# A change to a kernel

A Trainium2 kernel in raw Bass. Each change is traced through the code before it is run; then its result is given, and at the end why.

## The inputs

From the reference program:

~~~python
D_MODEL = 1024
BATCH = 1
SEQ = 1024
DEPTH = 1
DEC_BATCH = 8
DEC_SEQ = 1
PAST_LEN = 8192
PAGE_SIZE = 128
MIX_WIDTH = D_MODEL
LRU_WIDTH = (3 * MIX_WIDTH) // 8
LRU_HEADS = 6
LRU_HEAD_DIM = LRU_WIDTH // LRU_HEADS
CONV_WIDTH = 4
LRU_C = 8.0
MLSTM_WIDTH = (3 * MIX_WIDTH) // 8
MLSTM_HEADS = 4
MLSTM_HEAD_DIM = MLSTM_WIDTH // MLSTM_HEADS
MLSTM_CHUNK = 128
POOL_WIDTH = MIX_WIDTH - LRU_WIDTH - MLSTM_WIDTH
POOL_WINDOWS = (2, 4, 8, 16)
POOL_GROUPS = 4
POOL_GROUP_DIM = POOL_WIDTH // POOL_GROUPS
POOL_BUF = 15
D_FF = 4 * D_MODEL
EPS = 1e-6
IN_COLS = 2 * LRU_WIDTH + 4 * MLSTM_WIDTH + 2 * MLSTM_HEADS + POOL_WIDTH
kernel_name = "hybrid_rglru_mlstm_pool_decode_step"
~~~

The reference program's inputs, by name, type and shape:

~~~text
x_prompt: float32 [1, 1024, 1024]
x_sample: float32 [8, 1, 1024]
state_lru_h: float32 [1, 8, 384]
state_lru_conv: float32 [1, 8, 3, 384]
state_mlstm_C: float32 [1, 8, 4, 96, 96]
state_mlstm_n: float32 [1, 8, 4, 96]
state_mlstm_m: float32 [1, 8, 4]
state_pool: float32 [1, 8, 15, 256]
c_prompt: float32 [1, 1024]
c_sample: float32 [8, 1024]
norm1_g: float32 [1, 1024]
norm2_g: float32 [1, 1024]
w_ada: float32 [1, 1024, 6144]
b_ada: float32 [1, 6144]
w_in: float32 [1, 1024, 2568]
conv_w: float32 [1, 4, 384]
conv_b: float32 [1, 384]
lru_wa: float32 [1, 6, 64, 64]
lru_ba: float32 [1, 6, 64]
lru_wx: float32 [1, 6, 64, 64]
lru_bx: float32 [1, 6, 64]
lru_lam: float32 [1, 384]
mlstm_bi: float32 [1, 4]
mlstm_bf: float32 [1, 4]
mlstm_norm_g: float32 [1, 4, 96]
pool_w: float32 [1, 4, 64, 64]
pool_scale: float32 [1, 4, 64]
w_out: float32 [1, 1024, 1024]
w_ff1: float32 [1, 1024, 4096]
w_ff2: float32 [1, 4096, 1024]
final_g: float32 [1024]
~~~

## The kernel

This version passes the check below. Parts that the changes do not touch are left out, as marked.

~~~python
from contextlib import ExitStack
import numpy as np
import concourse.bass as bass
from concourse import mybir
ALU = mybir.AluOpType
ACT = mybir.ActivationFunctionType
AX_X = mybir.AxisListType.X
F32 = mybir.dt.float32
F32R = mybir.dt.float32r
P = 128
D = 1024
SEQ = 1024
DEC = 8
TOK = SEQ + DEC
CH = TOK // 3
NCH = 3
LAST = CH - DEC
KT = D // P
LRU_T = 3
ML_T = 3
POOL_T = 2
HEADS, HD = 4, 96
HV = HD + 1
# ... lines 24 to 28 left out
LC = 128
NLC = SEQ // LC
# ... lines 31 to 33 left out
NADA = 6 * KT
AH = KT // 2
NPAIR = NADA // 2
ADA_START = (0, 4, 1, 5, 2, 6, 3, 7)
ADA_FIRST = 2 * len(ADA_START)
N_MIX = 2 * LRU_T + 3 * ML_T + POOL_T
N_KQO = LRU_T + 3 * ML_T
N_OUT = KT
N_FF = FF_BLOCKS * 2 * KT
OUT_USES = 2 * KT
N_UNITS = N_MIX + OUT_USES + N_FF
RAW = 4
FUS = 4
# ... lines 47 to 53 left out
N_EARLY_W = 3
R0 = NADA - N_EARLY_W
# ... lines 56 to 63 left out
UNIT_KIND = [("k", 0), ("k", 1)] + [("xr", t) for t in range(3)] + [("k", 2)] + [("q", t) for t in range(3)] + \
# ... lines 65 to 67 left out
def unit_of(kind, t):
    return UNIT_KIND.index((kind, t))
def plan_mix():
    raws = [("ADA", i, h) for i in ADA_START for h in range(2)]
# ... lines 72 to 95 left out
    for kt in range(KT):
# ... lines 97 to 100 left out
    for kt in range(KT):
        p.append(("N", 2, kt))
        if kt in (4, 7):
# ... lines 104 to 107 left out
    after = {6: [("G1",)], 7: [("G2",)], 9: [("G3",)], 10: [("LRUC", 0)], 11: [("G4",)],
             12: [("LRUG", 0)], 13: [("LRUA", 0)], 14: [("LRUM", 0)], 15: [("LRUC", 1)],
             17: [("LRUG", 1)], 18: [("LRUA", 1)], 19: [("LRUM", 1)], 20: [("LRUC", 2)],
             22: [("LRUG", 2)], 23: [("LRUA", 2)], 24: [("LRUM", 2)], 25: [("SMA",)],
             26: [("TS",), ("LD", 0)]}
    o = 3 * N_KQO - 3 * ML_T
    for i, at in enumerate((1, 3, 5, 8, 10, 13, 16, 19)):
# ... lines 115 to 117 left out
    for at, steps in ((0, [("SMK",)]), (2, [("SMB", 0)]), (3, [("SMB", 1)]), (7, [("SMB", 2)]), (8, [("SMB", 3)]),
                      (9, [("LDO", 0)]), (10, [("SMC",), ("Y", 0)]), (12, [("Y", 1), ("POOLV", 0)]),
                      (14, [("YS",)]), (15, [("Y", 2), ("POOLV", 1)]), (16, [("Y", 3)]), (17, [("POOL", 0), ("POOLD",)]), (18, [("POOL", 1), ("Y", 4)]),
                      (19, [("Y", 5)]), (21, [("Y", 6)]), (22, [("Y", 7)])):
        after.setdefault(o + at, []).extend(steps)
    for u in range(2, N_MIX):
        for c in range(NCH):
# ... lines 125 to 127 left out
            elif u - 2 < len(pairs):
                p.append(refill(("ADA", pairs[u - 2], c - 1)))
            if c == 1 and u + 1 < N_MIX:
                p.append(refill(("W", u + 1)))
# ... lines 132 to 138 stand in the diff
def bank_uses(plan):
    count = {b: 0 for b in AUX}
    use = {}
    def add(key, bank):
        use[key] = (bank, count[bank])
        count[bank] += 1
    for s in plan:
# ... lines 146 to 154 left out
        elif k in ("G1", "G2", "G3", "G4", "Y", "YS"):
# ... lines 156 to 166 left out
        elif k == "AB":
            add(("A", s[1]), "X1")
            add(("B", s[1]), "X2")
# ... lines 170 to 180 stand in the diff
    return use
class Rise:
    def __init__(self, sem):
        self.sem, self.base, self.off = sem, 0, 0
    @property
    def at(self):
        return self.base + self.off
    def enter(self, i, per):
        self.before, self.per = self.at, per
# ... lines 190 to 195 left out
def plan_pieces(plan):
    out = []
    for s in plan:
        if s[0] == "N":
# ... lines 200 to 211 stand in the diff
    use = bank_uses(plan)
    pieces = plan_pieces(plan)
    full_at = {k: n for n, (k, _) in enumerate(pieces)}
    target = dict(pieces)
    P_MIX = len(pieces)
# ... lines 217 to 225 left out
    U_FF = N_MIX + OUT_USES
    SKEW = OUT_USES - N_OUT
# ... lines 228 to 233 left out
    with ExitStack() as ctx:
        SLOT = TOK * 4
# ... lines 236 to 240 left out
        def at(name, shape, off, dt=F32):
            return nc.alloc_sbuf_tensor_at(name, shape, dt, offset=off)
# ... lines 243 to 245 left out
        H_hi = new("H_hi", [P, KT, TOK], F32R)
        H_lo = new("H_lo", [P, KT, TOK], F32R)
# ... lines 248 to 250 left out
        RAWW = new("RAWW", [P, RAW, KT * P])
        W_hi = new("W_hi", [P, 2, KT * P], F32R)
        W_lo = new("W_lo", [P, 2, KT * P], F32R)
        rX = region(KT * SLOT)
        X = at("X", [P, KT, TOK], rX)
        slot = [rY + k * SLOT for k in range(2 * KT)]
        X0T = at("X0T", [P, KT, TOK], rY)
        WV_hi = at("WV_hi", [P, KT, VCOLS], slot[8], F32R)
        XR = [at(f"XR{t}", [P, SEQ + CONV - 1], slot[3 + t]) for t in range(3)]
# ... lines 260 to 265 stand in the diff
        INVS = at("INVS", [P, CH], rH + (5 + POOL_FIN) * SLOT)
        WR = [at(f"WR{u}", [P, KT * P], slot[12 + u]) for u in range(N_EARLY_W)]
        HS = [at(f"HS{t}", [P, TOK], slot[8 + t]) for t in range(3)]
        PA = [at(f"PA{j}", [P, TOK], slot[1 + j]) for j in range(2)]
        PB = [at(f"PB{j}", [P, TOK], slot[6 + j]) for j in range(2)]
# ... lines 271 to 283 left out
        NM, EX = inx("NM", [P, HEADS, LC]), inx("EX", [P, HEADS, LC])
        KW, CN = inx("KW", [P, HEADS, HD]), inx("CN", [HD, HEADS, HV])
        T1, NUM = inx("T1", [P, HEADS, HV]), inx("NUM", [P, HEADS, HV])
        HM = [inx(f"HM{b}", [P, HEADS, HD]) for b in range(4)]
        OT = inx("OT", [P, ML_T, LC])
        FU = new("FU", [P, FUS, 3 * LC])
        ST = [new(f"ST{b}", [P, TOK]) for b in range(2)]
        rN = region(14 * LC * 4)
        SQ, SS = at("SQ", [P, 2, CH], rN), at("SS", [P, TOK], rN + 2 * CH * 4)
        GT = at("GT", [P, 2, CH], rN)
# ... lines 294 to 302 left out
        SG = inx("SG", [P, 3 * ML_T, DEC])
        BDL = at("BDL", [P, 2 * LRU_T, P], slot[0])
        BDP = new("BDP", [P, POOL_T, P])
# ... lines 306 to 325 left out
        DB = [ctx.enter_context(nc.psum_tensor(f"D{c}", [P, 512], F32)) for c in range(NCH)]
        XB = {n: ctx.enter_context(nc.psum_tensor(n, [P, 512], F32)) for n in AUX}
# ... lines 328 to 333 left out
        def col(name, k=0, n=1, p0=0, p1=P):
            a = _COLS[name][0] + k
            return COLS[p0:p1, a:a + n]
# ... lines 337 to 348 left out
        def sem(name):
            return ctx.enter_context(nc.semaphore(name))
        d_full = [sem(f"dense{c}_full") for c in range(NCH)]
        d_free = [sem(f"dense{c}_free") for c in range(NCH)]
        x_full = {b: sem(f"{b}_full") for b in AUX}
        x_free = {b: sem(f"{b}_free") for b in AUX}
        raw_in = [sem(f"raw{r}_in") for r in range(RAW)]
        w_hi_ready, w_lo_ready = sem("w_hi_ready"), sem("w_lo_ready")
        full_ready = sem("full_ready")
        hi_ready, lo_ready = sem("hi_ready"), sem("lo_ready")
        sq_ready, ss_done = sem("sq_ready"), sem("ss_done")
# ... lines 360 to 384 left out
        ld_kqv = [sem(f"ld_kqv{b}") for b in range(2)]
# ... lines 386 to 395 left out
        fin_ready, out_done = sem("fin_ready"), sem("out_done")
# ... lines 397 to 428 left out
        def bank(key):
            return XB[use[key][0]]
        def wait_full(e, key):
            b, n = use[key]
            e.wait_ge(x_full[b], n + 1)
        def free(key):
            return x_free[use[key][0]]
        block = ctx.enter_context(nc.Block())
        @block.sync
        def _(sp):
# ... lines 439 to 461 left out
            for s in plan:
# ... lines 463 to 481 left out
                elif k == "D" and s[2] == NCH - 1:
                    u = s[1]
                    kind, t = UNIT_KIND[u]
# ... lines 485 to 546 left out
                    sp.dma_start(HS8[:], sy_d).then_inc(ld_y8, 16)
                elif k == "LDO":
# ... lines 549 to 556 stand in the diff
            wait_full(sp, ("A", NLC - 1))
            wait_full(sp, ("U", NLC - 1))
# ... lines 559 to 562 left out
            sp.dma_start(O["C_p"], CN[:]).then_inc(c_out, 16)
            sp.wait_ge(full_ready, full_at[("Y", NLC - 1)] + 1)
# ... lines 565 to 567 left out
            sp.dma_start(O["m_p"], MP[:]).then_inc(out_done, 16)
# ... lines 569 to 592 left out
            for kt in range(POOL_FIN, KT):
                sp.wait_ge(fin_ready, (NCH - 1) * KT + kt - POOL_FIN + 1)
                store(kt, NCH - 1)
                if kt in POOL_STORED:
                    sp.wait_ge(fin_pool, POOL_STORED.index(kt) + 1)
                    store(POOL_STORED.index(kt), NCH - 1)
            sp.wait_ge(s_out, 32)
            sp.wait_ge(out_done, 16 * (7 + NCH * KT))
        def piece_views(where, f):
            kind, kt, t0, n = where
            hi, lo = (Y_hi, Y_lo) if kind in ("Y", "Y3") else (H_hi, H_lo)
            if kind in ("Y3", "HS"):
                w = ML_T if kind == "Y3" else KT
                return hi[:, kt:kt + w, t0:t0 + n], lo[:, kt:kt + w, t0:t0 + n], \
                    FU[:, f, 0:w * n].rearrange("p (j t) -> p j t", j=w)
            return hi[:, kt, t0:t0 + n], lo[:, kt, t0:t0 + n], FU[:, f, 0:n]
# ... lines 609 to 617 stand in the diff
        def u_unit(j):
            return N_MIX - LRU_T - POOL_T + j
        def pool_windows(e, j, link):
            U, A, B = ST[u_unit(j) % 2], PA[j], PB[j]
# ... lines 622 to 634 left out
        def steps_of(paired=None):
# ... lines 636 to 642 left out
        def next_parts(paired):
            out = {}
# ... lines 645 to 651 stand in the diff
        FF_SLOT = [(P_FF + q) % FUS for q in range(PER)]
        @block.gpsimd
        def _(pool):
            def w_lo(u, raw, s, src=None):
                pool.wait_ge(w_hi_ready, u + 1)
                hi_v, lo_v = (WZ_hi[:], WZ_lo[:]) if s is None else (W_hi[:, s, :], W_lo[:, s, :])
                nc.gpsimd.tensor_tensor(lo_v, RAWW[:, raw, :] if src is None else src[:], hi_v.bitcast(F32),
                                        ALU.subtract).then_inc(w_lo_ready, 1)
            def lo(n, hi_v, lo_v, fu_v):
                pool.wait_ge(hi_ready, n + 1)
                nc.gpsimd.tensor_tensor(lo_v, fu_v, hi_v.bitcast(F32), ALU.subtract).then_inc(lo_ready, 1)
# ... lines 663 to 667 left out
            def add_square(n, c, s, square=None):
                pool.wait_ge(sq_ready, (n if square is None else square) + (N_SQ + 1))
                nc.gpsimd.tensor_tensor(SS[:, c * CH:(c + 1) * CH], SS[:, c * CH:(c + 1) * CH], SQ[:, s, :],
                                        ALU.add).then_inc(ss_done, 1)
                pool.wait_ge(ss_done, n + 1)
            nc.gpsimd.memset(SS[:], 0.0).then_inc(ss_zero, 1)
            for s in plan:
# ... lines 675 to 680 left out
                elif k == "N":
                    lo(full_at[s], *views(s))
# ... lines 683 to 695 stand in the diff
                        pool.wait_ge(d_free[c], u_unit(0) + 1)
                    pool_windows(nc.gpsimd, 0, link)
                    pool.wait_ge(u_kept, 1)
                    U = ST[u_unit(0) % 2]
                    for e, ((p0, p1), src) in enumerate(zip(HALVES, (PA[0], PB[0]))):
                        link(nc.gpsimd.tensor_scalar(src[p0:p1, 0:SEQ], src[p0:p1, 0:SEQ], col("inv_win", 0, 1, p0, p1), None, ALU.mult))
                        nc.gpsimd.tensor_tensor(U[p0:p1, 0:SEQ], src[p0:p1, 0:SEQ], U[p0:p1, 0:SEQ], ALU.subtract).then_inc(u_diff, 1)
# ... lines 703 to 705 left out
            def units(first, g, hidden=None, piece=None, square=None, paired=None):
                parts = next_parts(paired)
                for q, (j, c, _, _) in enumerate(steps_of(paired)):
                    if q in parts:
                        v = parts[q][0]
                        w_lo(g * RAW + (first + v), (first + v + R0) % RAW, (first + v) % 2)
                    if hidden is not None:
                        f = hidden * RAW + j
                        lo(piece + q, tile(Y_hi, f, c * CH, (c + 1) * CH),
                           tile(Y_lo, f, c * CH, (c + 1) * CH), FU[:, FF_SLOT[q], 0:CH])
                    if q == 5 and paired == 1:
                        w_lo(N_UNITS - 1, (N_UNITS - 1 + R0) % RAW, None)
                    if square is not None:
                        if paired != 1 or q < 6:
                            add_square(square + q, c, q % 2)
                        elif q % 2 == 0:
                            add_square(square + 6 + c, c, 0, square + q)
# ... lines 723 to 727 left out
            for k, (v, c, m) in enumerate(OUT_STEPS):
                u = N_MIX + v + 1
                if k == KT:
                    pool.wait_ge(w_lo_ready, u)
# ... lines 732 to 736 left out
            w_lo(U_FF + 1, (U_FF + 1 + R0) % RAW, (U_FF + 1) % 2)
            for c in range(1, NCH):
# ... lines 739 to 744 stand in the diff
                units(U_FF + KT, g)
            with pool.Fori(0, FF_BLOCKS - 2) as b:
# ... lines 747 to 759 left out
        def _(act):
# ... lines 761 to 765 left out
            def w_hi(u, raw, s, landed, bank=NCH - 1, uses=None, to=None):
                if raw is None:
# ... lines 768 to 774 stand in the diff
                    act.wait_ge(d_full[bank], n + 1)
                elif uses is not None:
                    act.wait_ge(d_full[bank], uses)
                nc.scalar.activation(W_hi[:, s, :] if to is None else to[:], WR[u][:] if raw is None else RAWW[:, raw, :],
                                     ACT.Copy).then_inc(w_hi_ready, 1)
            def hi(n, hi_v, fu_v):
                act.wait_ge(full_ready, n + 1)
                nc.scalar.activation(hi_v, fu_v, ACT.Copy).then_inc(hi_ready, 1)
            def hi_key(key):
                h, _, f = views(key)
                hi(full_at[key], h, f)
# ... lines 786 to 804 left out
            for s in plan:
                k = s[0]
                if k == "SQ":
                    _, c, part = s
# ... lines 809 to 814 left out
                elif k == "WV":
                    act.wait_ge(ld_wv, 16)
                    k0 = 2 * s[1]
# ... lines 818 to 837 left out
                elif k == "D":
                    _, u, c = s
# ... lines 840 to 842 left out
                    kind, t = UNIT_KIND[u]
# ... lines 844 to 895 left out
                elif k == "G3":
                    act.wait_ge(nm_ready, 1)
                    nc.scalar.activation(GR[:, R_INT, :], GR[:, R_M, :], ACT.Exp, bias=MPC[:], scale=-1.0).then_inc(int_ready, 1)
# ... lines 899 to 915 stand in the diff
                    nc.scalar.activation(SR[:, :, 2], SR[:, :, 3], ACT.Exp, scale=-1.0).then_inc(sma_e, 1)
# ... lines 917 to 922 stand in the diff
                    if q in parts:
                        w, last, use_of = parts[q]
                        w_hi(g * RAW + (first + w), (first + w + R0) % RAW, (first + w) % 2,
# ... lines 926 to 934 stand in the diff
                        w_hi(u, (u + R0) % RAW, None, 16 * ((u + R0) // RAW + 1), to=WZ_hi)
                    if square is not None:
                        act.wait_ge(d_free[bank], n)
                        if paired != 1 or q < 8:
                            act.wait_ge(ss_done, square + (q - 1))
                        elif q % 2 == 0:
                            act.wait_ge(ss_done, square + 6 + c)
                        else:
                            wait_full(act, ("SUM", c - 1))
                        nc.scalar.activation(SQ[:, q % 2, :], tile(X, g * RAW + j, c * CH, (c + 1) * CH), ACT.Square).then_inc(sq_ready, 1)
                    if between is not None and q >= 6:
                        between(q - 6)
            def out_done(v):
                k = OUT_LAST[v]
                return k % NCH, N_MIX + k // NCH + 1
            def highs(c, kts):
                for kt in kts:
                    hi_norm(*norm2_piece(c, kt), 3 * KT, kt)
# ... lines 953 to 956 left out
            for k, (v, c, m) in enumerate(OUT_STEPS):
                if c <= 1:
                    weights(N_MIX + v + 1)
                act.wait_ge(d_free[k % NCH], N_MIX + k // NCH + 1)
                if k >= 2:
                    act.wait_ge(ss_done, k - 1)
                nc.scalar.activation(SQ[:, k % 2, :], X[:, m, c * CH:(c + 1) * CH], ACT.Square).then_inc(sq_ready, 1)
                if k == KT:
                    mod_ready(act)
                    root(("NORM", 2, 0), 0)
                if k in OUT_NORM:
# ... lines 968 to 975 stand in the diff
                    c = SUM_AFTER.index(k)
                    wait_full(act, ("SUM", c))
                    nc.scalar.activation(RT[:, 0, c, :], bank(("SUM", c))[:, 0:3], ACT.Sqrt, bias=EPT[:], scale=1.0 / D
                                         ).then_inc(free(("SUM", c)), 1)
                if k == 3:
                    for kt in range(POOL_FIN):
                        nc.scalar.activation(XG[kt][:], X[:, kt, (NCH - 1) * CH:], ACT.Copy, scale=col("gf", kt)).then_inc(scaled, 1)
# ... lines 983 to 998 left out
        def _(dve):
# ... lines 1000 to 1005 left out
            def tell(ins, s, n):
                ins.then_inc(s, 1)
                dve.wait_ge(s, n)
            def slot_free(n):
                if not (isinstance(n, int) and n < FUS):
                    dve.wait_ge(lo_ready, n - (FUS - 1))
                return (n % FUS) if isinstance(n, int) else None
            def put_free(ins, key):
                tell(ins, free(key), use[key][1] + 1)
# ... lines 1015 to 1023 left out
            def modulation(key):
                j, (bk, n) = 2 * key[1], use[key]
                wait_full(dve, key)
                ps = XB[bk][:, 0:32].rearrange("p (e b) -> p e b", e=2)[:, :, 0:DEC + 1]
                put_free(V.tensor_tensor(MOD[:, j:j + 2, :], ps, wide(col("b_ada", j, 2), DEC + 1), ALU.add), key)
                if j // KT in (1, 4):
                    link(V.scalar_tensor_tensor(out=MOD[:, j:j + 2, :], in0=MOD[:, j:j + 2, :], scalar=1.0,
                                                in1=wide(col("g1" if j < 2 * KT else "g2", j % KT, 2), DEC + 1), op0=ALU.add, op1=ALU.mult))
            def normed(x, norm, kt, n, shift, scale):
                f = slot_free(n)
                c, inv = norm[-1], bank(norm)
                if kt < KT:
                    _, _, a, w = norm_target(c, kt)
                    one = V.scalar_tensor_tensor(out=FU[:, f, 0:w], in0=x[:, kt, a:a + w], scalar=MOD[:, scale + kt, 0:1],
                                                 in1=inv[:, 0:w], op0=ALU.mult, op1=ALU.mult)
                    if kt >= SHIFTED:
                        link(one)
                        one = V.tensor_scalar(FU[:, f, 0:w], FU[:, f, 0:w], MOD[:, shift + kt, 0:1], None, ALU.add)
                    one.then_inc(full_ready, 1)
                else:
                    v = FU[:, f, 0:KT * DEC].rearrange("p (k b) -> p k b", k=KT)
                    link(V.tensor_tensor(v, x[:, :, SEQ:], over(inv[:, LAST:CH], KT), ALU.mult))
                    link(V.tensor_tensor(v, v, MOD[:, scale:scale + KT, 1:], ALU.mult))
                    V.tensor_tensor(v, v, MOD[:, shift:shift + KT, 1:], ALU.add).then_inc(full_ready, 1)
            def inverse_root(norm, c):
                dve.wait_ge(root_ready, NORMS.index(norm) + 1)
                link(V.reciprocal(bank(norm)[:, 0:CH], SS[:, c * CH:(c + 1) * CH]))
# ... lines 1051 to 1062 left out
            for s in plan:
                k = s[0]
                if k == "SQ":
                    _, c, part = s
# ... lines 1067 to 1071 left out
                elif k == "NS":
                    inverse_root(s, s[1])
                elif k == "N":
                    normed(X0T, ("NS", s[1]), s[2], full_at[s], 0, KT)
# ... lines 1076 to 1083 stand in the diff
                    V.tensor_tensor(WV_lo[:, k0:k0 + 2, :], WV_raw[:, k0:k0 + 2, :], WV_hi[:, k0:k0 + 2, :].bitcast(F32), ALU.subtract).then_inc(wv_lo, 1)
                elif k == "V":
                    t = s[1]
# ... lines 1087 to 1164 left out
                elif k == "D" and UNIT_KIND[s[1]][0] == "gr":
                    _, u, c = s
                    t, n = UNIT_KIND[u][1], full_at[s]
                    dve.wait_ge(d_free[c], u + 1)
# ... lines 1169 to 1194 stand in the diff
                    put_free(V.tensor_tensor(T1[:], bank(B)[:, 0:HEADS * HV].rearrange("p (h v) -> p h v", h=HEADS),
# ... lines 1196 to 1233 stand in the diff
                    for c in range(NCH):
                        dve.wait_ge(d_free[c], u + 1)
                    U = ST[u % 2]
# ... lines 1237 to 1247 left out
                        pool_windows(V, 1, link)
                elif k == "POOLD":
                    U = ST[u_unit(1) % 2]
# ... lines 1251 to 1265 stand in the diff
                    link(V.tensor_tensor(SR[:, :, 1], SR[:, :, 1], SR[:, :, 3], ALU.subtract))
                    tell(V.tensor_tensor(SR[:, :, 0], GR[:, R_I, 0:DEC], SR[:, :, 3], ALU.subtract), sma_t, 1)
                elif k == "SMB":
# ... lines 1269 to 1307 left out
            def units(first, g, residual=None, hidden=None, piece=None, paired=None, between=None):
                for q, (j, c, bank, v) in enumerate(steps_of(paired)):
                    a, n = c * CH, g * RAW + (first - SKEW + v + 1)
                    if hidden is not None:
                        dve.wait_ge(d_free[bank], n)
                        slot_free(piece + q)
                        V.tensor_tensor(FU[:, FF_SLOT[q], 0:CH], GT[:, q % 2, :], GT[:, q % 2, :], ALU.mult).then_inc(full_ready, 1)
                        continue
                    gate, tiles = residual
                    add_residual(c, bank, n, tiles * RAW + j, tiles * RAW + (gate + j))
                    if between is not None and q >= 6:
                        between(q - 6)
# ... lines 1320 to 1328 stand in the diff
                    u = N_MIX + v + 1
                    dve.wait_ge(w_lo_ready, u)
                    dve.wait_ge(w_hi_ready, u + 1)
                    V.tensor_tensor(W_lo[:, u % 2, :], RAWW[:, (u + R0) % RAW, :], W_hi[:, u % 2, :].bitcast(F32),
                                    ALU.subtract).then_inc(w_lo_ready, 1)
                    dve.wait_ge(ld_xres[m], 16)
                add_residual(c, k % NCH, N_MIX + k // NCH + 1, m, 2 * KT + m)
                if k == KT + 1:
# ... lines 1337 to 1345 stand in the diff
                step.enter(g, 2 * RAW)
                units(U_FF + KT, g, residual=(5 * KT, g))
                step.leave(KT // RAW)
# ... lines 1349 to 1387 left out
        def _(pe):
            T = nc.tensor
            def take(key):
                b, n = use[key]
                if n:
                    pe.wait_ge(x_free[b], n)
                return XB[b]
            def done(ins, key):
                ins.then_inc(x_full[use[key][0]], 1)
# ... lines 1397 to 1408 left out
            def ada_turn(key):
# ... lines 1410 to 1412 left out
                for e in range(2):
                    one = T.matmul(ps[:, 16 * e:16 * e + DEC + 1], ADS[:, e * P:(e + 1) * P], SEL[:], start=True, stop=True)
                done(one, key)
            def sum_squares(key, c, added, upto):
# ... lines 1417 to 1430 stand in the diff
            pe.wait_ge(sel_ready, 1)
            pe.wait_ge(ones_ready, 7)
            for s in plan:
# ... lines 1434 to 1453 left out
                elif k == "D":
                    _, u, c = s
# ... lines 1456 to 1460 left out
                elif k == "DK":
                    _, u, c, k0, k1 = s
# ... lines 1463 to 1490 left out
                elif k == "LRUG":
                    t = s[1]
                    pe.wait_ge(xc_ready, t + 1)
                    pe.wait_ge(ld_bdl, 16)
                    for g in range(2):
                        for c in range(NCH):
# ... lines 1497 to 1503 stand in the diff
                            one = T.transpose(ps[0:DEC, j * P:(j + 1) * P], SG[:, w * ML_T + j, :], IDN[:])
                        done(one, ("TS", w))
                elif k == "S":
                    c = s[1]
                    b = c % 2
                    pe.wait_ge(ld_kqv[b], 16 * 3 * (c // 2 + 1))
# ... lines 1510 to 1551 left out
                elif k == "YS":
                    pe.wait_ge(ld_y8, 16)
                    ps = take(s)
                    for j in range(ML_T):
# ... lines 1556 to 1579 stand in the diff
            def ff2(b, u, p, pairs):
                with pe.Fori(*pairs) as g:
                    units(u, b * KT + g, Y_hi, Y_lo, lambda c: b * (2 * PER) + (p + NCH * (KT - 1) + c + 1))
            for k, (v, c, m) in enumerate(OUT_STEPS):
                u = N_MIX + v
                if c <= 1:
                    pe.wait_ge(w_lo_ready, u + 1)
                pe.wait_ge(lo_ready, P_MIX)
                pe.wait_ge(d_free[k % NCH], N_MIX + k // NCH)
                dense(u % 2, c, Y_hi, Y_lo, k % NCH)
# ... lines 1590 to 1597 stand in the diff
                ff2(b, U_MID + KT, P_MID, (0, KT // 2))
            ff1(0, U_LAST, (0, KT // 2))
            ff2(0, U_LAST + KT, P_LAST, (0, KT // 2 - 1))
            def column_sums(c):
                pe.wait_ge(ss_done, N_SQ + NCH * (KT - 2) + c + 1)
# ... lines 1603 to 1614 left out
            for k in range(2 * NCH):
                j, c, bank_of, v = k % 2, k // 2, k % NCH, k // NCH
                if c == 0:
# ... lines 1618 to 1624 stand in the diff
                    dense(s, c, Y_hi, Y_lo, bank_of, KT // 2, KT)
                    spread(c - 1, ("NORM", 3, c - 1))
# ... lines 1627 to 1631 left out
def kernel(**inputs):
# ... lines 1633 to 1636 left out
    def units(w):
        k, n = w.shape
        return w.reshape(k // P, P, n // P, P).transpose(2, 1, 0, 3).reshape(n // P, P, (k // P) * P)
# ... lines 1640 to 1645 left out
    ff1 = units(a["w_ff1"][0])
# ... lines 1647 to 1709 left out
~~~

## The check

Each version is built for the chip and then run in the instruction-level simulator with its race detector on. The run must end, and the outputs must be finite and agree with the reference within bounds. A version can fail by a data race, a semaphore race, a deadlock, NaN or inf, wrong values, a read of memory that it has not written, or a refusal by the build. The simulator fills memory that was never written with NaN and refuses most reads of bytes that still belong to an earlier tile.

## Change 1, to the kernel above

~~~diff
--- before.py
+++ after.py
@@ -132,7 +132,15 @@
             p.extend(after.get(3 * u + c, []))
             if u - 2 < len(pairs):
                 p.append(("ADA", pairs[u - 2], c) if c < 2 else ("ADT", pairs[u - 2]))
-    return p, raws
+    split = {"S": ("EX", "S", "SX"), "AB": ("AB", "NU", "HN", "HM"), "U": ("U", "CN"), "Y": ("Y", "YD"), "YS": ("YS", "YSD"),
+             "TS": ("TS", "TSD"), "ADT": ("ADT", "ADM")}
+    out = []
+    for s in p:
+        if s[0] == "POOL":
+            out += [(k, s[1], c) for c in range(NCH) for k in ("POOL", "POOLY")]
+        else:
+            out += [(k, *s[1:]) for k in split.get(s[0], (s[0],))]
+    return out, raws
 AUX = ["X0", "X1", "X2", "X3", "X4"]
 def dense_use(u, c):
     return ((2 * c + u) % NCH, (2 * c + u) // NCH) if u < 2 else (c, u)
@@ -170,11 +178,11 @@
         elif k == "U":
             add(s, "X0")
         elif k == "POOL":
-            for c in range(NCH):
-                add((*s, c), ("X1", "X2")[c % 2])
+            add(s, ("X1", "X2")[s[2] % 2])
     for n in (2, 3):
         for c in range(NCH):
             add(("NORM", n, c), ("X0", "X1", "X2")[c])
+    add(("FIRST",), "X3")
     for c in range(NCH):
         add(("SUM", c), "X4")
     add(("NORM", 3, NCH), "X3")
@@ -200,12 +208,12 @@
             out.append((s, norm_target(s[1], s[2])))
         elif s[0] == "D" and UNIT_KIND[s[1]][0] == "gr":
             out.append((s, ("Y", UNIT_KIND[s[1]][1], s[2] * CH, CH)))
-        elif s[0] == "Y":
-            out.append((s, ("Y3", LRU_T, s[1] * LC, LC)))
-        elif s[0] == "YS":
-            out.append((s, ("Y3", LRU_T, SEQ, DEC)))
-        elif s[0] == "POOL":
-            out += [((*s, c), ("Y", LRU_T + ML_T + s[1], c * CH, CH)) for c in range(NCH)]
+        elif s[0] == "YD":
+            out.append((("Y", s[1]), ("Y3", LRU_T, s[1] * LC, LC)))
+        elif s[0] == "YSD":
+            out.append((("YS",), ("Y3", LRU_T, SEQ, DEC)))
+        elif s[0] == "POOLY":
+            out.append((("POOL", *s[1:]), ("Y", LRU_T + ML_T + s[1], s[2] * CH, CH)))
     return out
 def build(nc, I, O):
     plan, raw_seq = plan_mix()
@@ -260,6 +268,7 @@
         XC, RG = at("XC", [P, TOK], slot[6]), at("RG", [P, TOK], slot[7])
         IG, AG, TH = at("IG", [P, TOK], slot[11]), at("AG", [P, TOK], slot[12]), at("TH", [P, TOK], slot[13])
         BT, MU = at("BT", [P, TOK], slot[14]), at("MU", [P, TOK], slot[15])
+        WX_hi, WX_lo = (at(f"WX_{n}", [P, KT * P], slot[KT - 1 + k * KT], F32R) for k, n in enumerate(("hi", "lo")))
         WZ_hi, WZ_lo = (at(f"WZ_{n}", [P, KT * P], rH + k * SLOT, F32R) for k, n in enumerate(("hi", "lo")))
         DG = [at(f"DG{c}", [P, 3, LC], rH + (2 + c) * SLOT) for c in range(NCH)]
         XG = [at(f"XG{j}", [P, CH], rH + (5 + j) * SLOT) for j in range(POOL_FIN)]
@@ -549,8 +558,8 @@
                     for i in range(2):
                         sp.wait_ge(st_stored[i], 16 * st_count(N_KQO, i))
                     load_o(0)
-                elif k == "Y" and s[1] < NLC - 1:
-                    sp.wait_ge(full_ready, full_at[s] + 1)
+                elif k == "YD" and s[1] < NLC - 1:
+                    sp.wait_ge(full_ready, full_at[("Y", s[1])] + 1)
                     load_o(s[1] + 1)
             def load_residual(m):
                 sp.dma_start(X[:, m, :], I["x"][m * P:(m + 1) * P, :]).then_inc(ld_xres[m], 16)
@@ -609,9 +618,11 @@
         def views(key):
             return piece_views(target[key], full_at[key] % FUS)
         def norm_pieces(c):
-            return range(KT + 1 if c == NCH - 1 else KT)
+            return [KT, *range(KT)] if c == NCH - 1 else list(range(KT))
+        def norm2_at(c, kt):
+            return P_MIX + c * KT + norm_pieces(c).index(kt)
         def norm2_piece(c, kt):
-            n = P_MIX + c * KT + kt
+            n = norm2_at(c, kt)
             return n, *piece_views(norm_target(c, kt), n % FUS)
         def norm_done(c):
             return (c + 1) * KT + (c == NCH - 1)
@@ -645,7 +656,7 @@
             for p in range(2):
                 if paired != p:
                     out[6 * p] = (2 * p + 1, NCH - 1, 2 * p - 1)
-                if p != 1 or paired != 1:
+                if (p, paired) not in ((0, 0), (1, 1)):
                     out[6 * p + 5 if p == paired else 6 * p + 3] = (2 * p + 2, 1 if p == paired else NCH - 1, 2 * p + (p == paired))
             return out
         OUT_NORM = {KT + 3 + i: range(i, i + 1) for i in range(KT)}
@@ -683,13 +694,14 @@
                 elif k == "D":
                     if s in full_at:
                         lo(full_at[s], *views(s))
-                elif k in ("Y", "YS"):
-                    if k == "Y" and s[1] == 0:
+                elif k in ("YD", "YSD"):
+                    if k == "YD" and s[1] == 0:
                         pool.wait_ge(s_out, 32)
-                    lo(full_at[s], *views(s))
-                elif k == "POOL":
-                    for c in range(NCH):
-                        lo(full_at[(*s, c)], *views((*s, c)))
+                    key = (k[:-1], *s[1:])
+                    lo(full_at[key], *views(key))
+                elif k == "POOLY":
+                    key = ("POOL", *s[1:])
+                    lo(full_at[key], *views(key))
                 elif s == ("POOLV", 0):
                     pool.wait_ge(h_ready, LRU_T)
                     for c in range(NCH):
@@ -739,6 +751,7 @@
                 lows(c, norm_pieces(c))
             clear()
             pool.wait_ge(ss_zero, 3)
+            pool.wait_ge(w_lo_ready, U_FF + 3)
             for g in range(KT // RAW):
                 units(U_FF, g, hidden=g, piece=g * PER + P_FF, paired=0 if g == 0 else None)
             with pool.Fori(0, KT // RAW) as g:
@@ -768,7 +781,7 @@
                     act.wait_ge(ld_w[u], 16)
                 else:
                     act.wait_ge(raw_in[raw], landed)
-                if to is not None:
+                if to is not None and uses is None:
                     pass
                 elif uses is None and u >= 2:
                     bank, n = dense_use(u - 2, NCH - 1)
@@ -899,17 +912,16 @@
                     nc.scalar.activation(GR[:, R_W, :], GR[:, R_A, :], ACT.Exp, bias=GR[:, R_NM, LC - 1:LC]).then_inc(ga, 1)
                     act.wait_ge(gv, 4)
                     nc.scalar.activation(GR[:, R_EM, :], GR[:, R_EM, :], ACT.Exp, scale=-1.0).then_inc(ga, 1)
-                elif k == "S":
+                elif k == "EX":
                     act.wait_ge(ex_ready, s[1] + 1)
                     nc.scalar.activation(EX[:], EX[:], ACT.Exp).then_inc(ex_exp, 1)
-                elif k == "AB":
+                elif k == "HN":
                     act.wait_ge(z_ready, s[1] + 1)
                     nc.scalar.activation(SM4[:, 5, :], SM4[:, 4, :], ACT.Sqrt, bias=EPT[:], scale=1.0 / HD).then_inc(z_root, 1)
-                elif k in ("Y", "YS"):
-                    hi_key(s)
-                elif k == "POOL":
-                    for c in range(NCH):
-                        hi_key((*s, c))
+                elif k in ("YD", "YSD"):
+                    hi_key((k[:-1], *s[1:]))
+                elif k == "POOLY":
+                    hi_key(("POOL", *s[1:]))
                 elif k == "SMA":
                     act.wait_ge(sma_t, 1)
                     nc.scalar.activation(SR[:, :, 0:2], SR[:, :, 0:2], ACT.Exp).then_inc(sma_e, 1)
@@ -917,6 +929,9 @@
                 elif k == "SMC":
                     act.wait_ge(smc_z, 1)
                     nc.scalar.activation(D32[:, 5:6], D32[:, 4:5], ACT.Sqrt, bias=EPT[0:DEC * HEADS, :], scale=1.0 / HD).then_inc(smc_root, 1)
+            def relu(q, bank, n):
+                act.wait_ge(d_full[bank], n)
+                nc.scalar.activation(GT[:, q % 2, :], DB[bank][:, 0:CH], ACT.Relu).then_inc(d_free[bank], 1)
             def units(first, g, hidden=None, piece=None, square=None, paired=None, between=None):
                 parts = next_parts(paired)
                 for q, (j, c, bank, v) in enumerate(steps_of(paired)):
@@ -926,9 +941,13 @@
                              g * 16 + 16 * ((first + w + R0) // RAW + 1), last, g * RAW + (first - SKEW + use_of + 1))
                     n = g * RAW + (first - SKEW + v + 1)
                     if hidden is not None:
-                        act.wait_ge(d_full[bank], n)
-                        act.wait_ge(full_ready, piece + (q - 1))
-                        nc.scalar.activation(GT[:, q % 2, :], DB[bank][:, 0:CH], ACT.Relu).then_inc(d_free[bank], 1)
+                        if paired != 0 or q > 1:
+                            act.wait_ge(full_ready, piece + (q - 1))
+                            if paired == 0 and q == 5:
+                                act.wait_ge(d_full[bank], n)
+                                nc.scalar.activation(GT[:, q % 2, :], XB["X3"][:, 0:CH], ACT.Relu).then_inc(d_free[bank], 1)
+                            else:
+                                relu(q, bank, n)
                         hi(piece + q, tile(Y_hi, hidden * RAW + j, c * CH, (c + 1) * CH), FU[:, FF_SLOT[q], 0:CH])
                     if q == 5 and paired == 1:
                         u = N_UNITS - 1
@@ -968,8 +987,15 @@
                     highs(0, OUT_NORM[k])
             root(("NORM", 2, 1), 1)
             weights(U_FF + 1)
-            highs(1, norm_pieces(1))
+            highs(1, (0, 1))
             root(("NORM", 2, 2), 2)
+            act.wait_ge(ss_done, NCH * KT)
+            highs(1, (2,))
+            relu(0, 0, U_FF - SKEW + 1)
+            highs(1, (3, 4))
+            relu(1, 1, U_FF - SKEW + 1)
+            w_hi(U_FF + 2, (U_FF + 2 + R0) % RAW, None, 16 * ((U_FF + 2 + R0) // RAW + 1), *out_done(OUT_USES - 1), to=WX_hi)
+            highs(1, (5, 6, 7))
             highs(2, norm_pieces(2))
             def last_roots(k):
                 if k in SUM_AFTER:
@@ -1076,8 +1102,8 @@
                     if s[2] == KT - 1:
                         dve.wait_ge(full_ready, full_at[s] + 1)
                         dve.sem_inc(free(("NS", s[1])), 1)
-                elif k == "ADT":
-                    modulation(s)
+                elif k == "ADM":
+                    modulation(("ADT", s[1]))
                 elif k == "WV":
                     k0 = 2 * s[1]
                     dve.wait_ge(wv_hi, s[1] + 1)
@@ -1169,26 +1195,31 @@
                     f = slot_free(n)
                     tell(V.tensor_tensor(FU[:, f, 0:CH], GT[:, (NCH * t + c) % 2, :], HS[t][:, c * CH:(c + 1) * CH], ALU.mult),
                          full_ready, n + 1)
-                elif k == "TS":
+                elif k == "TSD":
                     for w in range(2):
                         wait_full(dve, ("TS", w))
                         put_free(V.tensor_copy(QK8[:, w, :], bank(("TS", w))[0:DEC, 0:HEADS * HD]), ("TS", w))
-                elif k == "S":
+                elif k == "EX":
                     c = s[1]
-                    dve.wait_ge(ld_kqv[c % 2], 16 * 3 * (c // 2 + 1))
                     if c == 0:
                         tell(V.memset(CN[:], 0.0), cn_ready, 1)
                         dve.wait_ge(ld_dec, 16)
                         dve.wait_ge(ld_mask, 16)
+                    else:
+                        wait_full(dve, ("A", c - 1))
                     dve.wait_ge(ld_nm, 16 * (c + 1))
                     link(V.tensor_tensor(EX[:], NM[:], wide(colh(0, c), LC), ALU.add))
                     tell(V.tensor_tensor(EX[:], EX[:], over(MASK[:], HEADS), ALU.min), ex_ready, c + 1)
+                elif k == "SX":
+                    c = s[1]
+                    if c:
+                        wait_full(dve, ("U", c - 1))
                     wait_full(dve, ("KT", c))
                     put_free(V.tensor_tensor(KW[:], heads(bank(("KT", c))[:, 0:HEADS * HD]), wide(colh(1, c), HD), ALU.mult), ("KT", c))
                     dve.wait_ge(ex_exp, c + 1)
-                    wait_full(dve, s)
-                    put_free(V.tensor_tensor(EX[:], bank(s)[:, 0:HEADS * LC].rearrange("p (h t) -> p h t", h=HEADS), EX[:], ALU.mult), s)
-                elif k == "AB":
+                    wait_full(dve, ("S", c))
+                    put_free(V.tensor_tensor(EX[:], bank(("S", c))[:, 0:HEADS * LC].rearrange("p (h t) -> p h t", h=HEADS), EX[:], ALU.mult), ("S", c))
+                elif k == "NU":
                     c = s[1]
                     A, B = ("A", c), ("B", c)
                     wait_full(dve, B)
@@ -1196,38 +1227,44 @@
                                              wide(colh(2, c), HV), ALU.mult), B)
                     wait_full(dve, A)
                     put_free(V.tensor_tensor(NUM[:], bank(A)[:, 0:HEADS * HV].rearrange("p (h v) -> p h v", h=HEADS), T1[:], ALU.add), A)
+                elif k == "HN":
+                    c = s[1]
                     den = NUM[:, :, HD]
                     link(V.scalar_tensor_tensor(out=SM4[:, 0, :], in0=den, scalar=-1.0, in1=den, op0=ALU.mult, op1=ALU.max))
                     link(V.tensor_tensor(SM4[:, 1, :], SM4[:, 0, :], colh(3, c), ALU.max))
                     link(V.reciprocal(SM4[:, 2, :], SM4[:, 1, :]))
                     if c >= 4:
-                        dve.wait_ge(x_full["X3"], use[("Y", c - 4)][1] + 1)
+                        wait_full(dve, ("Y", c - 4))
                     link(V.tensor_tensor(HM[c % 4][:], NUM[:, :, 0:HD], wide(SM4[:, 2, :], HD), ALU.mult))
                     link(V.tensor_tensor(T1[:, :, 0:HD], HM[c % 4][:], HM[c % 4][:], ALU.mult))
                     tell(V.tensor_reduce(SM4[:, 4, :], T1[:, :, 0:HD], AX_X, ALU.add), z_ready, c + 1)
+                elif k == "HM":
+                    c = s[1]
                     dve.wait_ge(z_root, c + 1)
                     link(V.reciprocal(SM4[:, 6, :], SM4[:, 5, :]))
                     tell(V.tensor_tensor(HM[c % 4][:], HM[c % 4][:], wide(SM4[:, 6, :], HD), ALU.mult), hm_ready, c + 1)
-                elif k == "U":
-                    c = s[1]
+                elif k == "CN":
+                    c, key = s[1], ("U", s[1])
+                    wait_full(dve, ("B", c))
                     link(V.tensor_tensor(CN[:], CN[:], wide(DECB[:].rearrange("p (h c) -> p h c", c=NLC + 1)[:, :, c], HV), ALU.mult))
-                    wait_full(dve, s)
-                    put_free(V.tensor_tensor(CN[:], bank(s)[0:HD, 0:HEADS * HV].rearrange("p (h v) -> p h v", h=HEADS), CN[:], ALU.add), s)
-                elif k in ("Y", "YS"):
-                    n = full_at[s]
+                    wait_full(dve, key)
+                    put_free(V.tensor_tensor(CN[:], bank(key)[0:HD, 0:HEADS * HV].rearrange("p (h v) -> p h v", h=HEADS), CN[:], ALU.add), key)
+                elif k in ("YD", "YSD"):
+                    key = (k[:-1], *s[1:])
+                    n = full_at[key]
                     f = slot_free(n)
-                    wait_full(dve, s)
-                    if k == "Y":
+                    wait_full(dve, key)
+                    if k == "YD":
                         dve.wait_ge(ld_o, 16 * (s[1] + 1))
-                    w = LC if k == "Y" else DEC
+                    w = LC if k == "YD" else DEC
                     for j in range(ML_T):
-                        o = OT[:, j, :] if k == "Y" else SG[:, 2 * ML_T + j, :]
-                        one = V.scalar_tensor_tensor(out=FU[:, f, j * w:(j + 1) * w], in0=bank(s)[:, j * w:(j + 1) * w],
+                        o = OT[:, j, :] if k == "YD" else SG[:, 2 * ML_T + j, :]
+                        one = V.scalar_tensor_tensor(out=FU[:, f, j * w:(j + 1) * w], in0=bank(key)[:, j * w:(j + 1) * w],
                                                      scalar=col("ml_g", j), in1=o, op0=ALU.mult, op1=ALU.mult)
                         if j < ML_T - 1:
                             link(one)
                     tell(one, full_ready, n + 1)
-                    dve.sem_inc(free(s), 1)
+                    dve.sem_inc(free(key), 1)
                 elif k == "POOLV":
                     j = s[1]
                     u = N_MIX - LRU_T - POOL_T + j
@@ -1251,15 +1288,13 @@
                     for e, ((p0, p1), src) in enumerate(zip(HALVES, (PA[1], PB[1]))):
                         tell(V.scalar_tensor_tensor(out=U[p0:p1, 0:SEQ], in0=src[p0:p1, 0:SEQ], scalar=col("inv_win", 1, 1, p0, p1),
                                                     in1=U[p0:p1, 0:SEQ], op0=ALU.mult, op1=ALU.subtract), u1_diff, e + 1)
-                elif k == "POOL":
-                    j = s[1]
-                    for c in range(NCH):
-                        n = full_at[(*s, c)]
-                        f = slot_free(n)
-                        wait_full(dve, (*s, c))
-                        tell(V.tensor_scalar(FU[:, f, 0:CH], bank((*s, c))[:, 0:CH], col("pool_scale", j), None, ALU.mult),
-                             full_ready, n + 1)
-                        dve.sem_inc(free((*s, c)), 1)
+                elif k == "POOLY":
+                    key = ("POOL", *s[1:])
+                    n = full_at[key]
+                    f = slot_free(n)
+                    wait_full(dve, key)
+                    tell(V.tensor_scalar(FU[:, f, 0:CH], bank(key)[:, 0:CH], col("pool_scale", s[1]), None, ALU.mult), full_ready, n + 1)
+                    dve.sem_inc(free(key), 1)
                 elif k == "SMA":
                     link(V.tensor_tensor(SR[:, :, 1], GR[:, R_LF, 0:DEC], M0[:], ALU.add))
                     link(V.tensor_tensor(SR[:, :, 3], SR[:, :, 1], GR[:, R_I, 0:DEC], ALU.max))
@@ -1320,9 +1355,9 @@
             mod_ready(dve)
             def pieces2(c, kts):
                 for kt in kts:
-                    normed(X, ("NORM", 2, c), kt, P_MIX + c * KT + kt, 3 * KT, 4 * KT)
-                if kt == norm_pieces(c)[-1]:
-                    dve.wait_ge(full_ready, P_MIX + c * KT + kt + 1)
+                    normed(X, ("NORM", 2, c), kt, norm2_at(c, kt), 3 * KT, 4 * KT)
+                if kt == KT - 1:
+                    dve.wait_ge(full_ready, norm2_at(c, kt) + 1)
                     dve.sem_inc(free(("NORM", 2, c)), 1)
             for k, (v, c, m) in enumerate(OUT_STEPS):
                 if k < KT:
@@ -1337,9 +1372,14 @@
                     inverse_root(("NORM", 2, 0), 0)
                 if k in OUT_NORM:
                     pieces2(0, OUT_NORM[k])
-            for c in range(1, NCH):
-                inverse_root(("NORM", 2, c), c)
-                pieces2(c, norm_pieces(c))
+            inverse_root(("NORM", 2, 1), 1)
+            pieces2(1, range(4))
+            inverse_root(("NORM", 2, 2), 2)
+            pieces2(1, range(4, KT))
+            dve.wait_ge(w_lo_ready, U_FF + 2)
+            dve.wait_ge(w_hi_ready, U_FF + 3)
+            V.tensor_tensor(WX_lo[:], RAWW[:, (U_FF + 2 + R0) % RAW, :], WX_hi[:].bitcast(F32), ALU.subtract).then_inc(w_lo_ready, 1)
+            pieces2(2, norm_pieces(2))
             for g in range(KT // RAW):
                 units(U_FF, g, hidden=g, piece=g * PER + P_FF, paired=0 if g == 0 else None)
             with dve.Fori(0, KT // RAW) as g:
@@ -1417,14 +1457,15 @@
                 pe.wait_ge(added, upto)
                 ps = take(key)
                 done(T.matmul(ps[:, 0:CH], ONE[:], SS[:, c * CH:(c + 1) * CH], start=True, stop=True), key)
-            def dense(s, c, hi, lo, bank, k0=0, k1=KT):
-                w_his, w_los = (WZ_hi, WZ_lo) if s is None else (W_hi[:, s, :], W_lo[:, s, :])
+            def dense(s, c, hi, lo, bank, k0=0, k1=KT, into=None):
+                w_his, w_los = s if isinstance(s, tuple) else (W_hi[:, s, :], W_lo[:, s, :])
+                out = (DB[bank] if into is None else into)[:, 0:CH]
                 for kt in range(k0, k1):
                     w_h, w_l = w_his[:, kt * P:(kt + 1) * P], w_los[:, kt * P:(kt + 1) * P]
                     a, b = c * CH, (c + 1) * CH
-                    T.matmul(DB[bank][:, 0:CH], w_h, hi[:, kt, a:b], start=(kt == 0), stop=False)
-                    T.matmul(DB[bank][:, 0:CH], w_h, lo[:, kt, a:b], start=False, stop=False)
-                    one = T.matmul(DB[bank][:, 0:CH], w_l, hi[:, kt, a:b], start=False, stop=(kt == KT - 1))
+                    T.matmul(out, w_h, hi[:, kt, a:b], start=(kt == 0), stop=False)
+                    T.matmul(out, w_h, lo[:, kt, a:b], start=False, stop=False)
+                    one = T.matmul(out, w_l, hi[:, kt, a:b], start=False, stop=(kt == KT - 1))
                 if k1 == KT:
                     one.then_inc(d_full[bank], 1)
             pe.wait_ge(c_ready, 1)
@@ -1497,7 +1538,9 @@
                             key = (*s, g, c)
                             done(T.matmul(take(key)[:, 0:CH], BDL[:, g * LRU_T + t, :], XC[:, c * CH:(c + 1) * CH], start=True, stop=True), key)
                 elif k == "TS":
-                    pe.wait_ge(d_free[NCH - 1], 3 + 2 * ML_T)
+                    for kind in ("k", "q"):
+                        d, n = dense_use(unit_of(kind, ML_T - 1), NCH - 1)
+                        pe.wait_ge(d_free[d], n + 1)
                     for w in range(2):
                         ps = take(("TS", w))
                         for j in range(ML_T):
@@ -1556,24 +1599,40 @@
                         one = T.transpose(ps[:, j * DEC:(j + 1) * DEC], HS8[:, j * P:(j + 1) * P], IDN[0:DEC, 0:DEC])
                     done(one, s)
                 elif k == "POOL":
-                    j = s[1]
-                    u = N_MIX - LRU_T - POOL_T + j
+                    _, j, c = s
+                    u = u_unit(j)
                     pe.wait_ge((u_diff, u1_diff)[j], 2)
                     pe.wait_ge(u_small, j + 1)
-                    for c in range(NCH):
-                        key = (*s, c)
-                        done(T.matmul(take(key)[:, 0:CH], BDP[:, j, :], ST[u % 2][:, c * CH:(c + 1) * CH], start=True, stop=True), key)
-            def units(first, g, hi, lo, ready, paired=False, norm_late=None):
+                    done(T.matmul(take(s)[:, 0:CH], BDP[:, j, :], ST[u % 2][:, c * CH:(c + 1) * CH], start=True, stop=True), s)
+            def first_pair():
+                for c in range(NCH):
+                    into = [None, None]
+                    for j in range(2):
+                        k = 2 * c + j
+                        if c == 0:
+                            pe.wait_ge(w_lo_ready, U_FF + j + 1)
+                        if k == 2 * NCH - 1:
+                            into[j] = take(("FIRST",))
+                        else:
+                            pe.wait_ge(d_free[k % NCH], U_FF - SKEW + k // NCH)
+                        if c == 0:
+                            pe.wait_ge(lo_ready, norm2_at(0, KT - 1) + 1)
+                            dense((U_FF + j) % 2, c, H_hi, H_lo, k % NCH)
+                        if k == 0:
+                            sum_squares(("NORM", 2, 2), 2, ss_done, NCH * KT)
+                    if c:
+                        for kt in range(KT):
+                            pe.wait_ge(lo_ready, norm2_at(c, kt) + 1)
+                            for j in range(2):
+                                dense((U_FF + j) % 2, c, H_hi, H_lo, (2 * c + j) % NCH, kt, kt + 1, into[j])
+            def units(first, g, hi, lo, ready, paired=False, spare=False):
                 for k in range(2 * NCH):
                     j, c, bank, v = (k % 2, k // 2, k % 3, k // 3) if paired else (k // 3, k % 3, k % 3, k // 3)
                     if k == 0 or k == (1 if paired else NCH):
                         pe.wait_ge(w_lo_ready, g * 2 + (first + j + 1))
                     pe.wait_ge(lo_ready, ready(c))
                     pe.wait_ge(d_free[bank], g * 2 + (first - SKEW + v))
-                    dense((first + j) % 2, c, hi, lo, bank)
-                    if norm_late is not None and k == 0:
-                        key, late_c, upto = norm_late
-                        sum_squares(key, late_c, ss_done, upto)
+                    dense((WX_hi, WX_lo) if spare and j == 0 else (first + j) % 2, c, hi, lo, bank)
             def ff1(b, u, pairs):
                 with pe.Fori(*pairs) as g:
                     units(u, b * KT + g, H_hi, H_lo, lambda c: P_MIX + norm_done(c))
@@ -1590,8 +1649,9 @@
                 if k == KT + 1:
                     sum_squares(("NORM", 2, 0), 0, ss_done, KT)
             sum_squares(("NORM", 2, 1), 1, ss_done, NCH * KT - 1)
-            units(U_FF, 0, H_hi, H_lo, lambda c: P_MIX + norm_done(c), paired=True, norm_late=(("NORM", 2, 2), 2, NCH * KT))
-            ff1(0, U_FF, (1, KT // 2))
+            first_pair()
+            units(U_FF, 1, H_hi, H_lo, lambda c: P_MIX + norm_done(c), spare=True)
+            ff1(0, U_FF, (2, KT // 2))
             ff2(0, U_FF + KT, P_FF, (0, KT // 2))
             with pe.Fori(0, FF_BLOCKS - 2) as b:
                 ff1(b, U_MID, (0, KT // 2))
@@ -1618,7 +1678,7 @@
                     pe.wait_ge(w_lo_ready, u + j + 1)
                 pe.wait_ge(lo_ready, P_LAST + NCH * (KT - 1) + c + 1)
                 pe.wait_ge(d_free[bank_of], u - SKEW + v)
-                s = None if j else u % 2
+                s = (WZ_hi, WZ_lo) if j else u % 2
                 if j == 0 and c:
                     dense(s, c, Y_hi, Y_lo, bank_of, 0, KT // 2)
                     column_sums(c - 1)
~~~

### Trace

1. The hunks in order.
 - `plan_mix`: steps are split into finer ones (EX/S/SX, AB/NU/HN/HM, U/CN, Y/YD, YS/YSD, TS/TSD, ADT/ADM, POOL/POOLY per c).
 - `bank_uses`: POOL keyed per c on X1/X2; `add(("FIRST",), "X3")` added between the NORM keys and `("NORM", 3, NCH)`.
 - `plan_pieces`: pieces taken at YD, YSD, POOLY under the old keys.
 - New tiles `WX_hi`, `WX_lo` at `slot[7]` and `slot[15]`.
 - SP: `load_o` moves to YD.
 - `norm_pieces`, `norm2_at`: c = 2 now starts with piece KT (the decode piece).
 - `next_parts`: entry (p, paired) = (0, 0) dropped.
 - Pool: YD/POOLY lows, plus a wait `w_lo_ready, U_FF + 3`.
 - ACT: `w_hi` condition, renamed steps, `relu`, new order of highs, early relus for q = 0 and 1, q = 5 read from X3, `WX_hi` written.
 - DVE: split steps, new waits on A, U and B, `WX_lo` written, pieces2 reordered.
 - PE: `dense` takes tuples and `into`; TS waits; `first_pair`; `units(..., spare=True)`; Fori from 2.

2. Split steps. Does a split move a reader ahead of its writer? For EX at c > 0, `wait_full(dve, ("A", c - 1))` precedes the overwrite of EX, so the previous product has been consumed. SX waits `("U", c - 1)` before KW is rewritten. CN waits `("B", c)` before CN is scaled. NU ends in `put_free`, whose `tell` waits on DVE, so HN reads a finished NUM. HN's wait becomes `wait_full(dve, ("Y", c - 4))`, the same X3 count as before. The removed `ld_kqv` wait guarded nothing that the printed EX and SX lines read: they read NM, MASK, EX, the `colh` columns and PSUM banks. These close.

3. POOL per c. PE unpacks `_, j, c = s`, the bank key is `s`, and POOLY rebuilds `("POOL", *s[1:])`. X1, X2, X1 alternate as before, and POOLY frees each. This closes.

4. Numbers. N_MIX = 6 + 9 + 2 = 17, OUT_USES = 16, U_FF = 33, SKEW = 8, R0 = 45. Unit 35 has raw slot (35 + 45) % 4 = 0 and landed value 16 · 21, the value that the dropped `units` entry would have used at g = 0.

5. WX space and lifetime. KT·P·4 = 4096 bytes against SLOT = 4128. Who else holds slots 7 and 15? Among others PB1, RG and MU, which belong to the mixer. Where Y lies is left out; tile 7 of Y would fit there. `w_hi(U_FF + 2, ..., *out_done(OUT_USES - 1), to=WX_hi)` takes the branch `elif uses is not None`. If the last out step is k = 23, that waits d_full[2] ≥ 25, after every output matmul, since matmuls complete in program order (the Trainium skill, TensorE page). Hidden tile f = 7 is written at g = 1, j = 3, downstream of matmuls issued after unit 35 on PE. This closes.

6. Counting w_lo_ready with two writers. Pool writes unit 34 and brings the count to 35 = U_FF + 2. DVE waits for 35, then raises it to 36. Pool waits `U_FF + 3` = 36 before its next `w_lo`. PE's spare unit waits g·2 + first + 1 = 2 + 33 + 1 = 36. No increment of one can stand in for the other. Dropping `out[5]` for paired 0 removes unit 35 from ACT and Pool together. This closes.

7. Early relus. GT shares rN with SQ: does relu(0) overwrite squares that Pool still reads? `act.wait_ge(ss_done, NCH * KT)` comes first, so all 24 adds are done. DVE q = 0 waits d_free[0] ≥ 26, raised by relu(0). ACT q = 2 waits full_ready ≥ piece + 1, so GT[0] has been read. This closes.

8. Order among ACT, DVE, PE and Pool in the norm. DVE pieces n = P_MIX + 8..11 need lo_ready up to P_MIX + 8, which is c = 0 complete. ACT does highs 0 and 1, then the root of (2, 2), which needs PE's sum after k = 0; of the norm pieces, that depends on c = 0 only. Piece P_MIX + 12 needs lo of kt 0. `w_hi(35)` follows highs 3 and 4, and DVE waits for it after piece 7, which needs lo_ready P_MIX + 12 (kt 3). No cycle. For c = 2, kt 7 has n = P_MIX + 16 + 8, and the total remains 25, so P_FF agrees.

9. Banks of `first_pair`. k = 0 to 4 use D0, D1, D2, D0, D1. k = 3 needs d_free[0] ≥ 26 (relu 0) and k = 4 needs d_free[1] ≥ 26 (relu 1). k = 5 writes X3 through `into[j] = take(("FIRST",))` and raises d_full[2]. The interleaved groups of j = 0 and j = 1 are in different banks, so `start` at kt = 0 clears neither partner. ACT q = 5 waits d_full[2] ≥ 27, reads X3, and raises d_free[2]. Later waits on d_free[2] ≥ 27 are met. The D counters close.

10. X3's own counters. `add(("FIRST",), "X3")` gives FIRST index n and `("NORM", 3, NCH)` index n + 1. What raises `x_full["X3"]` for FIRST? `done(ins, key)` does so, but `first_pair` calls no `done`; `dense` ends in `one.then_inc(d_full[bank], 1)`. What raises `x_free["X3"]`? The only reader is `nc.scalar.activation(GT[:, q % 2, :], XB["X3"][:, 0:CH], ACT.Relu).then_inc(d_free[bank], 1)`, with no `free(("FIRST",))`. No printed changed line raises either, and a left-out line is unchanged, so none can name FIRST.

11. Consequence. `take` does `if n: pe.wait_ge(x_free[b], n)`. For `("NORM", 3, NCH)` the wait is n + 1, while the X3 users before FIRST give n increments. One is missing for ever. `wait_full` on the same key would ask x_full ≥ n + 2 where n + 1 is the most that arrives. FIRST's own take asks only for n and passes, so the stall comes at the final norm, late in the run.

12. Is that key really taken? The PE lines for the last norm beyond `spread(c - 1, ("NORM", 3, c - 1))` are left out, as is `spread` itself. The key was in the table before the change, and PE's printed ways into aux banks by key are `take` and `done` (as in `sum_squares`). If the key were unused or reached otherwise, the missing count would be harmless. The printed design makes the hang the likely reading.

13. TS waits use `dense_use(unit_of(kind, 2), 2)` and d_free of that bank: for u ≥ 2 that is (2, u), hence u + 1 frees of D2. Those frees come from units earlier in the plan than TS. This closes.

14. Weighing. Slots, weights, norm order and D banks balance. X3 is counted for FIRST but neither filled nor freed in its semaphores. The forecast is that PE stops at the last norm's X3 use on every schedule. The remaining doubt is the unseen use of `("NORM", 3, NCH)`.

Verdict before the run: it deadlocks (chance of passing: 27 in 100).

### Result

The version deadlocked.

~~~text
DeadlockException: Deadlock detected!
simulate(): machine quiescent with 16 timeline(s) still parked — deadlock:
  The program has branches, so an instruction said to be still to come may never run.
  Core 0: PE is stuck at I-9971 (Matmult, kernel.py:1672): X3_free (Sem114) is 42 and must be >= 43. Everything found on this core that adds to it has run; DVE I-4176 (EventSemaphore, just before kernel.py:1196) is the last in program order.
  Core 0: PL is stuck at I-1423 (TensorTensor, kernel.py:771): inv_kept (Sem212) is 0 and must be >= 1. ACT I-3023 (Activation, kernel.py:1023) would add 1, but ACT is stuck at it.
  Core 0: ACT is stuck at I-3023 (Activation, kernel.py:1023): X3_full (Sem109) is 42 and must be >= 44. PE I-9972 (Matmult, kernel.py:1673) would add 1, but comes 1 instruction after I-9971, where PE is stuck.
  Core 0: DVE is stuck at I-9983 (EventSemaphore, just after kernel.py:1405): barrier_Pool_Activation_PE_DVE_SP_release (Sem97) is 0 and must be >= 1. PL I-9988 (EventSemaphore) would a
~~~

## Trying a fix

Steps 10 and 11 found it: `FIRST` takes X3's count 42 and signals only through D2, so PE asks `X3_free` for 43 and ACT `X3_full` for 44, both standing at 42. The borrow must keep its wait but take no count.

~~~diff
--- before.py
+++ after.py
@@ -183,5 +183,4 @@
         for c in range(NCH):
             add(("NORM", n, c), ("X0", "X1", "X2")[c])
-    add(("FIRST",), "X3")
     for c in range(NCH):
         add(("SUM", c), "X4")
@@ -1613,5 +1612,5 @@
                             pe.wait_ge(w_lo_ready, U_FF + j + 1)
                         if k == 2 * NCH - 1:
-                            into[j] = take(("FIRST",))
+                            into[j] = take(("NORM", 3, NCH))
                         else:
                             pe.wait_ge(d_free[k % NCH], U_FF - SKEW + k // NCH)
~~~

The borrowed bank still waits for 42 frees. The final norm then asks for 42 frees and 43 fills, which its own matmul completes. Its write over X3 follows the relu's read, because PE's next unit waits for `d_free[2]` at 27, raised by that relu. The other X3 counts stay as they were. What remains is a fault in values or races that the hang hid, and the left-out final lines. Chance of passing: 88 in 100.

The patched version passed the check.

The run confirms that the hang came from the borrow of X3, which the table counted and X3's semaphores never signalled, and that no further fault stops the simulator; on a chip it was not run. The patch cures the fault: the borrow keeps its wait, and D2's counters order fill, read and reuse. It gives up only the key `FIRST`. Keeping that key, with `("NORM", 3, NCH)` behind it on X3, would need X3's own full and free increments besides D2's.

## Why change 1 failed

A use index from `bank_uses` becomes a wait value in `take` and `wait_full`, so every earlier use of that bank must raise both of its semaphores; the rule comes from these lines. Before the change, every X3 use ahead of the final norm did so, and the counts matched. A chip would hang too (not run), since no instruction adds the missing count.

The trace in hindsight. The forecast was right, by the true cause. Steps 10 and 11 decided it. Step 12 rested on left-out lines for the use of `("NORM", 3, NCH)`; the message and the patched version settle that doubt, since the run ends once the key's index drops by one. The closing of the WX slots in step 5 leaned on the unseen layout of Y; the patched version keeps those lines and passed the check. That step's list of holders also omits tile 7 of `X0T`, which `rY` puts in slot 7; its printed use, in the `N` steps, comes before the output units.

To carry over. When a new key is added to a table whose positions become semaphore wait values, check that its producer and its reader increment that same bank's full and free semaphores, or that no later key on the bank waits behind it.
